# A change to a kernel

A Trainium2 kernel in raw Bass. Each change is traced through the code before it is run; then its result is given, and at the end why.

## The inputs

From the reference program:

~~~python
D_MODEL = 1024
BATCH = 1
SEQ = 512
DEPTH = 1
MEM_LEN = 256
RET_HEADS = 4
RET_HEAD_DIM = 128
RET_WIDTH = RET_HEADS * RET_HEAD_DIM
DIFF_HEADS = 4
DIFF_HALF_DIM = 64
DIFF_V_DIM = 2 * DIFF_HALF_DIM
DIFF_WIDTH = DIFF_HEADS * DIFF_V_DIM
MIX_WIDTH = RET_WIDTH + DIFF_WIDTH
IN_COLS = 4 * RET_WIDTH + 3 * DIFF_WIDTH
MEM_HEADS = 4
MEM_HEAD_DIM = D_MODEL // MEM_HEADS
D_FF = 2816
CHUNK = 128
Q_BLOCK = 128
EPS = 1e-6
NEG_BIG = -1e30
NEG_INF = -1e30
BIG = 1e30
NSA_HEADS = 16
NSA_GROUPS = 4
NSA_HPG = NSA_HEADS // NSA_GROUPS
NSA_DH = 64
NSA_SCALE = NSA_DH ** -0.5
CMP_BLOCK = 32
CMP_STRIDE = 16
CMP_HIDDEN = 128
SEL_BLOCK = 64
SEL_TOPK = 16
N_LOCAL_FORCED = 2
WINDOW = 512
SEL_QBLOCK = 32
WIN_QBLOCK = 128
ML_HEADS = 4
ML_DH = 128
ML_CHUNK = 64
CONV_WIDTH = 4
MEM_DH = 128
MEM_SCALE = MEM_DH ** -0.5
D_FF_2 = -(-8 * D_MODEL // (3 * 256)) * 256
N_BRANCH = 3
NSA_Q = NSA_HEADS * NSA_DH
NSA_KV = NSA_GROUPS * NSA_DH
ML_W = ML_HEADS * ML_DH
def setup_inputs(seed=0):
    out = dict(first_inputs(seed))
    for name, value in second_inputs(seed + 1).items():
        if name != "x":
            out[name + "_2"] = value
    return out
def setup_inputs(seed=0):
    import zlib
    import numpy as np
    out = dict(_drawn_inputs(seed))
    spreads = {}
    factors = {'norm_ffn1': 3.304,
     'ret_norm': 5.545,
     'diff_q_norm': 4.184,
     'diff_k_norm': 4.155,
     'diff_norm': 3.497,
     'norm_mem_q': 8.0,
     'norm_mem_kv': 8.0,
     'mem_q_norm': 8.0,
     'mem_k_norm': 8.0,
     'norm_ffn2': 6.054,
     'cmp_pe_k_2': 64.0,
     'ml_conv_b_2': 28.545,
     'g_mem_2': 5.377,
     'cmp_w1_k_2': 5.018,
     'cmp_w2_k_2': 5.064,
     'cmp_pe_v_2': 8.0,
     'ml_head_g_2': 8.0}
    for name, (base, spread) in spreads.items():
        noise = np.random.default_rng([zlib.crc32(name.encode()), seed]).standard_normal(out[name].shape)
        drawn = base * np.exp(spread * noise) if base else spread * noise
        out[name] = __import__('jax').numpy.asarray(drawn.astype(out[name].dtype))
    for name, factor in factors.items():
        out[name] = (out[name] * factor).astype(out[name].dtype)
    return out
~~~

## The kernel

This version passes the check below. Parts that the changes do not touch are left out, as marked.

~~~python
from contextlib import ExitStack, contextmanager
import numpy as np
import concourse.bass as bass
from concourse import mybir
F32 = mybir.dt.float32
F32R = mybir.dt.float32r
ACT = mybir.ActivationFunctionType
ALU = mybir.AluOpType
AX = mybir.AxisListType
P = 128
D = 1024
T = 512
M = 256
KD = D // P
# ... lines 15 to 17 left out
KF = FF // P
# ... lines 19 to 27 left out
CHUNKS = (4, 7, 4, 7)
# ... lines 29 to 46 left out
NORM = dict(stats=1, free3=1, rcp=1, roots=1, spreads=1, h32s=KD, hhis=KD, hlos=KD)
RAW = dict(stats=1, free3=1, rcp=1, roots=1, spreads=1, hhis=KD, hlos=KD)
QUERY_RAW = dict(stats=1, free3=1, hhis=KD, hlos=KD)
# ... lines 50 to 52 left out
PRE2 = dict(stats=1, free3=2, rcp=1, roots=1, spreads=2, h32s=KD, hhis=KD, hlos=KD, xs=KD)
# ... lines 54 to 57 left out
FFN_DOWN = dict(products=DOWN, splits=DOWN, highs=DOWN, hhis=KF, hlos=KF, squares=KD, sums=KD - 1,
                longer=len(LONGER), **{f"free{b}": 1 for b in range(8)})
OUT_X = dict(products=8, splits=8, highs=8, hhis=KD, hlos=KD, xs=8, squares=8, sums=8)
OUT_Z = dict(products=8, splits=8, highs=8, hhis=KD, hlos=KD, free0=4, free1=4, squares=KD, sums=KD - 1)
# ... lines 62 to 64 left out
MIX = dict(products=36, splits=36, highs=36, free0=8, free1=8, free2=7, free3=2, free4=25, free5=25, free6=18, free7=8,
           strips=4, decays=4, scores=48, stats=17, spreads=16, sqs=16, rcp=16, rinv=16, normed=16, negmax=16, exps=32,
           dve=63, wholes=8, probs=16, turned=16, outs=8, gated=3, cats=4, hhis=KD, hlos=KD, plows=3, xs=8, squares=KD, sums=KD - 1,
# ... lines 68 to 73 left out
MEMA = dict(products=16, splits=16, highs=16, free0=4, free1=4, free2=4, free4=4, free5=4, free6=8, free7=4, stats=4,
            spreads=4, sqs=8, rcp=4, rinv=4, normed=4, scores=8, negmax=8, dve=20, probs=8, turned=8, outs=8, hhis=KD,
            hlos=KD, plows=3, xs=8, squares=KD, sums=KD - 1, cleared=1)
# ... lines 77 to 108 left out
CAT = dict(hhis=16, hlos=16)
MERGE = dict(products=6, splits=6, highs=6, free0=3, free1=3, dve=2)
STREAM = [
# ... lines 112 to 115 left out
    (KD, MERGE, [8, 8, 8, 4, 8, 4]), (1, OUT_Z, [8] * 8),
# ... lines 117 to 124 left out
class Counts:
    def __init__(self):
        self.base = {**{f"free{b}": 1 for b in range(8)}, "cats": 1, "xs": 1}
        self.turn, self.events = None, {}
    def at(self, name, more=0):
        value = self.base.get(name, 0) + more
        if self.turn is not None and self.events.get(name, 0):
            value = self.turn * self.events[name] + value
        return value
    def past(self, events, turns=1):
        for name, k in events.items():
            self.base[name] = self.base.get(name, 0) + k * turns
        for slot, k in slot_loads(events):
            self.base[f"loads{slot}"] = self.base.get(f"loads{slot}", 0) + k * turns
    @contextmanager
    def turns(self, engine, turns, events):
        with engine.Fori(0, turns) as i:
            self.turn = i
            self.events = {**events, **{f"loads{s}": k for s, k in slot_loads(events)}}
            yield i
        self.turn, self.events = None, {}
        self.past(events, turns)
def build(nc, xT, memT, mem2T, par, con, tab, headtab, w8, w7, w4, gatew, cmpw1, cmpw2, outT):
    with ExitStack() as ctx:
# ... lines 149 to 154 left out
        bank = [ctx.enter_context(nc.psum_tensor(f"bank{b}", [P, 512], F32)) for b in range(8)]
        x = sb("x", KD, T)
        hhi, hlo = sbr("hhi", KD, T), sbr("hlo", KD, T)
        def twofold(name, *shape):
            with nc.sbuf_tensor(name + "_r", [P, *shape], F32R) as rounded:
                pass
            return sb(name, *shape), rounded
        hid, hid_r = twofold("hid", KF, T)
        with nc.sbuf_tensor("bigr", [P, KD, T], F32R) as bigr:
            pass
        big = sb("big", KD * T)
# ... lines 166 to 184 left out
        sc = sb("sc", 2, T)
        ex = sb("ex", 3, T)
# ... lines 187 to 193 left out
        big8 = big[:, :].rearrange("p (k t) -> p k t", k=KD)
        stores = [(bigr[:, 0:4, :], bigr[:, 4:8, :]), (hhi, hlo)]
        w1c = big[:, :].rearrange("p (l h) -> p l h", l=CMP_L)
        sq = sc
# ... lines 198 to 202 left out
        exs = [ex[:, 0, :], ex[:, 1, :], ex[:, 2, :], o_sb[:, 0, :]]
# ... lines 204 to 206 left out
        scs = (sc[:, 0, :], sc[:, 1, :], hid[:, 12, :], hid[:, 13, :])
        kc_both = hid_r[:, 15, 0:GROUPS * 64].rearrange("p (g a) -> p g a", g=GROUPS)
# ... lines 209 to 214 left out
        row_parts = (hid_r[0:4, 18, :], hid_r[0:4, 20, :])
        PTr = hid[:, 8:12, :]
        vd = hid[:, 12:16, :]
        vr = big8[:, 0:4, :]
        km = big8[:, 4:8, :]
# ... lines 220 to 224 left out
        scm = (sc[:, 0, :], sc[:, 1, :], hid[:, 16, :], hid[:, 17, :])
        exm = (ex[:, 0, :], ex[:, 1, :], ex[:, 2, :], hid[:, 20, :])
        decay = hid[:, 18, :]
        v_gated, gate_decay = big8[:, 0:TT, :], big8[:, TT:2 * TT, :]
        quarter = tables_r[:, 0:2 * TT * P].rearrange("p (c k n) -> p c k n", c=2, k=TT)
        memory_parts = (hid_r[:, 16:20, :].rearrange("p (c a) (b n) -> p c (a b) n", c=2, n=P), parts[0], parts[1])
# ... lines 231 to 237 stand in the diff
        memt = memh_r[:, :, :].rearrange("p (a b) m -> p a (b m)", b=2)
        mix_high = [vs_r[:, :], var_r[:, :], hid_r[:, 21, :], hid_r[:, 12, :], hid_r[:, 16, :], hid_r[:, 17, :],
                    hid_r[:, 20, :], hid_r[:, 13, :]]
        mix_low = [hid_r[:, k, :] for k in range(KD)]
        third = PT_r[:, :, :].rearrange("p (c a) (b n) -> p c (a b) n", c=2, n=P)
        cat_high = [qs_r[:, 0, :], qs_r[:, 1, :], ks_r[:, 0, :], ks_r[:, 1, :], vs_r[:, :], o_r[:, 0, :], o_r[:, 1, :],
                    var_r[:, :], memt[:, 0, :], memt[:, 1, :], *(PT_r[:, k, :] for k in range(TT)), memt[:, 2, :], memt[:, 3, :]]
        cat_low = [hid_r[:, k, :] for k in range(16)]
# ... lines 246 to 257 left out
        q_heads = ((qs_r[:, 0, :], qs_r[:, 1, :], vs_r[:, :], hid_r[:, 6, :]),
                   (silu_r[:, 2, :], hid_r[:, 14, :], hid_r[:, 21, :], hid_r[:, 7, :]))
        k_parts = ((ks_r, silu_r[:, 0:2, :]), (bigr[:, 4:6, :], bigr[:, 6:8, :]))
        v_sparse = big8[:, 0:TT, :]
# ... lines 262 to 283 left out
        products = sem("panel_products")
# ... lines 285 to 299 left out
        hlos = sem("h_low_parts")
# ... lines 301 to 313 left out
        dves = sem("vector_steps")
# ... lines 315 to 317 left out
        hhis = sem("h_high_parts")
# ... lines 319 to 341 left out
        def _(sp):
            n = Counts()
            panel = {8: 0, 7: 0, 4: 0}
            source = {8: w8, 7: w7, 4: w4}
            before = RING
            for phase, (turns, events, ktiles) in enumerate(STREAM):
                c = slots_used(len(ktiles))
                per = {k: ktiles.count(k) for k in set(ktiles)}
                first = 0
# ... lines 351 to 440 left out
                if phase == 0:
# ... lines 442 to 445 left out
                    first = 1
# ... lines 447 to 463 left out
        def _(pool):
# ... lines 465 to 479 left out
            def split(nth, j, product=None, kt=KD, load=1, halves=False, pieces=1, pair=None):
                if product != "act":
                    pool.wait_ge(loaded[j], 16 * n.at(f"loads{j}", load))
# ... lines 483 to 488 left out
                if halves:
                    pool.tensor_tensor(low[:, 0:4, :], w[:, 0:4, :], high[:, 0:4, :].bitcast(F32),
                                       ALU.subtract).then_inc(longer, 1)
# ... lines 492 to 498 left out
                pool.tensor_tensor(low, w, high.bitcast(F32), ALU.subtract).then_inc(splits, 1)
# ... lines 500 to 509 left out
            def ffn_split(nth, made, pair=None):
                high, low = ((parts[nth] if pair is None else pair)[:, c, :, :] for c in range(2))
                pool.wait_ge(highs, made + nth + 1)
                pool.tensor_tensor(low, slot[nth][:, :, :], high.bitcast(F32), ALU.subtract).then_inc(splits, 1)
# ... lines 514 to 530 left out
            def out_product(events):
                cleared_before_turns()
                for q in range(KD):
                    split(q, q % RING, "act")
                    if q >= 2:
                        add_square(q - 2, q % 2)
                add_square(6, 0)
                n.past(events)
# ... lines 539 to 542 left out
            def memory_split(p, base):
                high, low = (memory_parts[p % 3][:, c, :, :] for c in range(2))
                pool.wait_ge(highs, base + p + 1)
                pool.tensor_tensor(low, slot[p % RING][:, :, :], high.bitcast(F32), ALU.subtract).then_inc(splits, 1)
# ... lines 547 to 555 left out
            for a, k in enumerate(LATE[3:]):
                pool.wait_ge(hhis, n.at("hhis", LATE.index(k) + 1))
                pool.tensor_tensor(mix_low[k], hid[:, k, :], mix_high[k].bitcast(F32), ALU.subtract).then_inc(plows, 1)
# ... lines 559 to 571 left out
            for a in range(3):
                pool.wait_ge(hhis, n.at("hhis", a + 4))
                pool.tensor_tensor(cross_low[:, a + 3, :], hid[:, a + 3, :], cross_high[:, a + 3, :].bitcast(F32),
                                   ALU.subtract).then_inc(plows, 1)
# ... lines 576 to 594 left out
            pool.tensor_tensor(gate_low[:, :, :], gate_w[:, :, :], gate_high[:, :, :].bitcast(F32), ALU.subtract).then_inc(gate_lows, 1)
# ... lines 596 to 613 left out
            with n.turns(pool, KD, MERGE):
                for q in range(6):
# ... lines 616 to 618 left out
                    pool.tensor_tensor(low, slot[q][:, 0:kt, :], high.bitcast(F32), ALU.subtract).then_inc(splits, 1)
# ... lines 620 to 625 left out
            for k in range(TAIL):
                pool.wait_ge(dves, n.at("dve", k + 1))
                pool.tensor_tensor(x[:, k, :], x[:, k, :], big8[:, k, :], ALU.add).then_inc(xs, 1)
        @block.tensor
        def _(pe):
            n = Counts()
            def panel(j, out, moving, stationary_tokens=False, k0=0, ks_=KD, start=True, stop=True, load=1):
                pe.wait_ge(loaded[j], 16 * n.at(f"loads{j}", load))
                if stationary_tokens:
                    for t in range(moving.shape[2] // P):
                        for k in range(ks_):
                            mm = pe.matmul(out(t), moving[:, k, t * P:(t + 1) * P], slot[j][:, k, :],
                                           start=(k == 0), stop=(k == ks_ - 1))
                else:
                    for k in range(ks_):
                        mm = pe.matmul(out, slot[j][:, k, :], moving[:, k0 + k, :],
                                       start=(start and k == 0), stop=(stop and k == ks_ - 1))
                mm.then_inc(products, 1)
            def h_panel(nth, out, stationary_tokens=False, ready=None, between=None, moving=(hhi, hlo),
                        kt=KD, start=True, stop=True, halves=None):
                high, low = (parts[nth % 2][:, c, :, :] for c in range(2))
                mhi, mlo = moving
                if halves is not None:
                    pe.wait_ge(longer, n.at("longer", halves + 1))
                else:
                    pe.wait_ge(splits, n.at("splits", nth + 1))
                if stationary_tokens:
                    for t in range(TT):
                        tokens = slice(t * P, (t + 1) * P)
                        if t >= 1 and between is not None:
                            between(t)
                        for k in range(KD):
                            pe.matmul(out(t), mhi[:, k, tokens], high[:, k, :], start=(k == 0), stop=False)
                            pe.matmul(out(t), mhi[:, k, tokens], low[:, k, :], start=False, stop=False)
                            mm = pe.matmul(out(t), mlo[:, k, tokens], high[:, k, :], start=False, stop=(k == KD - 1))
                else:
                    for k in range(kt):
                        if ready is not None:
                            pe.wait_ge(hhis, ready - kt + k + 1)
                        if halves is not None and k == 4:
                            pe.wait_ge(splits, n.at("splits", nth + 1))
                        pe.matmul(out, high[:, k, :], mhi[:, k, :], start=(start and k == 0), stop=False)
                        pe.matmul(out, low[:, k, :], mhi[:, k, :], start=False, stop=False)
                    for k in range(kt):
                        if ready is not None:
                            pe.wait_ge(hlos, ready - kt + k + 1)
                        mm = pe.matmul(out, high[:, k, :], mlo[:, k, :], start=False, stop=(stop and k == kt - 1))
                        if between is not None:
                            between(k)
                mm.then_inc(products, 1)
# ... lines 676 to 701 left out
            def tile_columns(k, freed=0):
                if k == 0:
                    emptied(3, freed)
# ... lines 705 to 724 left out
            def raw_high(nth, each=None):
# ... lines 726 to 728 left out
                for k in range(KD):
                    pe.wait_ge(hhis, n.at("hhis", k + 1))
                    pe.matmul(bank[nth][:, :], high[:, k, :], hhi[:, k, :], start=(k == 0), stop=False)
                    pe.matmul(bank[nth][:, :], low[:, k, :], hhi[:, k, :], start=False, stop=False)
                    if each is not None:
                        each(k)
            def raw_low(nth, a=0, b=KD, pair=None):
                for k in range(a, b):
                    pe.wait_ge(hlos, n.at("hlos", k + 1))
                    mm = pe.matmul(bank[nth][:, :], (parts[nth] if pair is None else pair)[:, 0, k, :], hlo[:, k, :], start=False, stop=(k == KD - 1))
# ... lines 739 to 757 left out
            def branches_turn():
# ... lines 759 to 770 left out
                for k in range(KD):
                    pe.wait_ge(hhis, n.at("hhis", k + 1))
                    for u, pair in enumerate((parts[0], entrance_parts)):
                        high, low = (pair[:, c, k, :] for c in range(2))
                        pe.matmul(bank[u][:, :], high, hhi[:, k, :], start=(k == 0), stop=False)
                        pe.matmul(bank[u][:, :], low, hhi[:, k, :], start=False, stop=False)
# ... lines 777 to 782 left out
                raw_low(1, 0, 4, entrance_parts)
                norm_spread()
                raw_low(1, 4, KD, entrance_parts)
# ... lines 786 to 792 left out
            def ffn(first_half, memory=False):
# ... lines 794 to 796 left out
                h_panel(2, bank[4][:, :])
                emptied(5)
                h_panel(3, bank[5][:, :])
                n.past(FFN_UP)
                with n.turns(pe, KF // 2 - 1, FFN_UP):
                    for u in range(2):
                        emptied(4 * u)
                        h_panel(2 * u, bank[4 * u][:, :])
                        emptied(4 * u + 1)
                        h_panel(2 * u + 1, bank[4 * u + 1][:, :])
# ... lines 807 to 809 left out
                for c, k in enumerate(CHUNKS):
                    for m in range(KD):
                        if c == 0:
                            emptied(m)
                        h_panel(c * KD + m, bank[m][:, :], ready=None if m else n.at("hlos", sum(CHUNKS[:c + 1])),
                                moving=stores[c % 2], kt=k, start=(c == 0), stop=(c == len(CHUNKS) - 1),
                                halves=LONGER.index(c * KD + m) if c * KD + m in LONGER else None)
                n.past(FFN_DOWN)
            def out_product(events):
                for m in range(KD):
                    if "xs" in events and m >= 2:
                        pe.wait_ge(xs, n.at("xs", m - 1))
                    elif "xs" in events:
# ... lines 823 to 829 stand in the diff
                emptied(b, k // 2)
                for a in range(len(lhs)):
                    mm = pe.matmul(bank[b][:, 0:width], lhs[a], rhs[a], start=(a == 0), stop=(a == len(lhs) - 1))
                mm.then_inc(scores, 1)
            def turn_probs(k, tile, source, p):
                pe.wait_ge(probs, n.at("probs", p))
                emptied(6, k)
                for b in range(tile):
                    mm = pe.transpose(bank[6][:, b * P:(b + 1) * P], source[:, b * P:(b + 1) * P], ident)
# ... lines 839 to 888 left out
            h_done = n.at("hlos")
            def values(p, banks, ready=None):
                q, (high, low) = p % 4, (parts[p % 2][:, c, :, :] for c in range(2))
                pe.wait_ge(splits, n.at("splits", p + 1))
                for t in range(TT):
# ... lines 894 to 897 left out
                    for j in range(2):
                        k = 2 * q + j
                        if ready is not None and t == 0:
                            pe.wait_ge(hhis, ready - KD + k + 1)
                        pe.matmul(out, hhi[:, k, tokens], high[:, j::2, :], start=(q == 0 and j == 0), stop=False)
                        pe.matmul(out, hhi[:, k, tokens], low[:, j::2, :], start=False, stop=False)
                for t in range(TT):
                    tokens = slice(t * P, (t + 1) * P)
                    out = bank[banks[t]][:, :].rearrange("p (h c) -> p h c", h=HEADS)
                    for j in range(2):
                        k = 2 * q + j
                        if ready is not None and t == 0:
                            pe.wait_ge(hlos, ready - KD + k + 1)
                        mm = pe.matmul(out, hlo[:, k, tokens], high[:, j::2, :], start=False, stop=(q == 3 and j == 1))
                mm.then_inc(products, 1)
            def dense(p, a, b):
# ... lines 914 to 921 left out
                for m in range(a, b):
                    k = m // 2 if m < 16 else m - 16
                    if p < 28:
                        moving = (hhi if m < 16 else hlo)[:, k, :]
                    else:
                        moving = (mix_high if m < 16 else mix_low)[k]
                    mm = pe.matmul(out, (low if m < 16 and m % 2 else high)[:, k, :], moving,
# ... lines 929 to 1073 left out
            def late(p, a, b, low_parts=False):
# ... lines 1075 to 1078 left out
                for t in range(a, b):
                    k = LATE[t]
                    if low_parts:
                        if k < 3:
                            pe.wait_ge(hlos, n.at("hlos", k + 1))
# ... lines 1084 to 1090 left out
            def last_tile(p, k, nth):
# ... lines 1092 to 1095 left out
                pe.wait_ge(hlos, n.at("hlos", 4 if nth == 1 else KD))
# ... lines 1097 to 1122 left out
            def query(p, a, b):
# ... lines 1124 to 1137 left out
                for m in range(a, b):
# ... lines 1139 to 1141 left out
                    elif p == 0:
                        pe.wait_ge(hlos, h_done - KD + k + 1)
# ... lines 1144 to 1182 left out
            def finished(p, a, b, low_parts=False):
# ... lines 1184 to 1187 left out
                for k in range(a, b):
                    if low_parts:
                        if k < 3:
                            pe.wait_ge(hlos, n.at("hlos", k + 1))
# ... lines 1192 to 1283 left out
            def double_columns(c, last):
                if last:
                    pe.wait_ge(*((gsquares, n.at("gsquares", KD)) if c else (squares, n.at("squares"))))
                    source = (sq, gsq)[c][:, 1, :]
                else:
                    pe.wait_ge(*((gsums, n.at("gsums", KD - 2)) if c else (sums, n.at("sums"))))
                    source = (ssum, gsum)[c]
# ... lines 1291 to 1437 left out
            def woven(first, count, piece):
                while count:
# ... lines 1440 to 1442 left out
                    first, count = first + b - a, count - (b - a)
# ... lines 1444 to 1628 left out
            def second_query(p, a, b):
# ... lines 1630 to 1633 left out
                for m in range(a, b):
                    k = m // 2 if m < 16 else m - 16
                    mm = pe.matmul(out, (low if m < 16 and m % 2 else high)[:, k, :], (hhi if m < 16 else hlo)[:, k, :],
# ... lines 1637 to 1677 left out
            def first_gate(a, b):
# ... lines 1679 to 1681 left out
                for m in range(a, b):
                    k = m // 2 if m < 16 else m - 16
                    mm = pe.matmul(bank[0][:, :], parts[0][:, 1 if m < 16 and m % 2 else 0, k, :],
                                   (hhi if m < 16 else hlo)[:, k, :], start=(m == 0), stop=(m == 23))
# ... lines 1686 to 1699 left out
            cat_highs, cat_lows = n.at("hhis"), n.at("hlos")
            n.past(CAT)
            def merge_panel(q, first=False):
# ... lines 1703 to 1705 left out
                if q % 2 == 0:
                    moving = [(hhi[:, k, :], hlo[:, k, :]) for k in range(KD)]
                else:
                    k0, kt = ((0, 8), (8, 4), (12, 4))[j]
                    moving = list(zip(cat_high, cat_low))[k0:k0 + kt]
                for k, (mhi, mlo) in enumerate(moving):
                    if first and q % 2:
# ... lines 1713 to 1715 left out
                for k, (mhi, mlo) in enumerate(moving):
                    if first and q % 2:
                        pe.wait_ge(hlos, cat_lows + k0 + k + 1)
                    mm = pe.matmul(bank[q % 2][:, :], high[:, k, :], mlo, start=False, stop=(k == len(moving) - 1))
# ... lines 1720 to 1722 left out
            n.past(MERGE)
            with n.turns(pe, KD - 1, MERGE):
                for q in range(6):
                    merge_panel(q)
            out_product(OUT_Z)
# ... lines 1728 to 1733 left out
        def _(act):
# ... lines 1735 to 1743 left out
            def square(k, parity, source):
                if k >= 2 or n.base.get("sums", 0):
                    act.wait_ge(sums, n.at("sums", k - 1))
                act.activation(sq[:, parity, 0:source.shape[1]], source, ACT.Square).then_inc(squares, 1)
            def tile_square(k, source):
                if k >= 2:
                    act.wait_ge(taken, n.at("taken", k - 1))
                act.activation(sq[:, k % 2, :], source, ACT.Square).then_inc(squares, 1)
# ... lines 1752 to 1767 left out
            def head_square(k, half, source, read):
                act.wait_ge(stats, n.at("stats", read))
                act.activation(sqh[:, half, 0:source.shape[1]], source, ACT.Square).then_inc(sqs, 1)
            def copy(out, source, b, scale=1.0):
                act.activation(out, source, ACT.Copy, scale=scale).then_inc(free[b], 1)
            def high_part(nth, j, product, load=1, kt=KD):
                act.wait_ge(loaded[j], 16 * n.at(f"loads{j}", load))
# ... lines 1775 to 1786 stand in the diff
                square_of(KD - 2)
                if following:
                    act.wait_ge(splits, n.at("splits", KD))
                    act.wait_ge(loaded[0], 16 * n.at("loads0", 1 + KD // RING))
                    act.wait_ge(products, n.at("products", KD - 1))
                    act.activation(parts[0][:, 0, :, :], slot[0][:, :, :], ACT.Copy).then_inc(highs, 1)
                    act.wait_ge(hlos, n.at("hlos", KD))
                    act.wait_ge(loaded[1], 16 * n.at("loads1", 1 + KD // RING))
                    act.activation(entrance_parts[:, 0, :, :], slot[1][:, :, :], ACT.Copy).then_inc(highs, 1)
                square_of(KD - 1)
                n.past(events)
# ... lines 1798 to 1800 left out
            def z_square(k):
# ... lines 1802 to 1804 left out
            def raw_tile(k, g):
                act.activation(hhi[:, k, :], x[:, k, :], ACT.Copy, scale=params[:, g + k:g + k + 1]).then_inc(hhis, 1)
            def up_turn(last, first=False):
                for u in range(2):
                    if u == 0 and not first:
                        high_part(2, 2, 1)
                    elif u and not last:
                        high_part(4, 0, 3, load=2)
                    act.wait_ge(free[4 * u], n.at(f"free{4 * u}", 1))
                    act.activation(silu[:, u, :], ex[:, u, :], ACT.Silu).then_inc(silus, 1)
                    if u == 0:
                        high_part(3, 3, 2)
                    elif not last:
                        high_part(5, 1, 4, load=2)
            def ffn_up(panel_first=False):
                if panel_first:
                    high_part(2, 2, 1)
# ... lines 1822 to 1824 left out
                if not panel_first:
                    high_part(2, 2, 1)
# ... lines 1827 to 1831 left out
                for part in EARLY:
                    last = part == EARLY[-1]
                    with n.turns(act, part[0] - (part == EARLY[0]), FFN_UP):
# ... lines 1835 to 1837 left out
                    for k in part[1]:
                        act.activation(stores[0][0][:, k, :], hid[:, k, :], ACT.Copy).then_inc(hhis, 1)
# ... lines 1840 to 1848 left out
            def z_square_down(m):
                act.wait_ge(products, n.at("products", DOWN - KD + m + 1))
                square(m, m % 2, bank[m][:, :])
                copy(big8[:, m, :], bank[m][:, :], m)
            def ffn_down(square_of, memory=False, begin=None):
                def hidden_highs(c, since=0, until=None):
                    k0 = sum(CHUNKS[:c])
                    for k in range(since, until or CHUNKS[c]):
                        act.activation(stores[c % 2][0][:, k, :], hid[:, k0 + k, :], ACT.Copy).then_inc(hhis, 1)
                high_part(0, 0, -1, kt=CHUNKS[0])
                high_part(1, 1, 0, kt=CHUNKS[0])
                n.past(CLEAR)
                for q in range(2, DOWN):
                    high_part(q, q % RING, q - 1, load=1 + q // RING, kt=CHUNKS[q // KD])
# ... lines 1863 to 1880 left out
                    if q == 3 * KD and begin is not None:
                        act.wait_ge(hlos, n.at("hlos", sum(CHUNKS[:2])))
                        act.wait_ge(mems, n.at("mems"))
                        act.activation(mem_high, memh[:, :, :], ACT.Copy).then_inc(mem_highs, 1)
                    if q >= DOWN - 6:
                        square_of(q - DOWN + 6)
                if begin is not None:
                    begin(0, n.at("products", DOWN), n.at("highs", DOWN), DOWN // RING)
                    square_of(6)
                    begin(1, n.at("products", DOWN), n.at("highs", DOWN), DOWN // RING)
                    square_of(7)
                else:
                    for k in range(6, KD):
                        square_of(k)
                n.past(FFN_DOWN)
            def memory_high(p, done, made, more=0):
                if p == 0:
                    act.wait_ge(hlos, n.at("hlos", KF))
                act.wait_ge(loaded[p % RING], 16 * n.at(f"loads{p % RING}", more + 2 + p // RING * 2))
                act.wait_ge(products, done + p - 2)
                act.activation(memory_parts[p % 3][:, 0, :, :], slot[p % RING][:, :, :], ACT.Copy).then_inc(highs, 1)
# ... lines 1902 to 1907 left out
            def exponential(k, width):
                act.wait_ge(negmaxs, n.at("negmax", k + 1))
                act.activation(ex[:, k % 3, 0:width], sc[:, k % 2, 0:width], ACT.Exp, bias=negmax[:, k % 2:k % 2 + 1],
# ... lines 1911 to 1916 left out
            for u in range(2):
                high_part(u, u, None)
# ... lines 1919 to 1930 left out
            def next_highs(first, until):
                for p in range(first, until):
# ... lines 1933 to 1939 left out
            for k in range(KD):
                act.wait_ge(h32s, n.at("h32s", k + 1))
                act.activation(hhi[:, k, :], h32[:, k, :], ACT.Copy).then_inc(hhis, 1)
# ... lines 1943 to 1959 left out
            for f in range(2):
                for t in range(MT):
                    b, at = 2 * f + t, 4 * f + 2 * t
                    act.activation(km[:, b, 0:M], bank[b][:, 0:M], ACT.Copy, scale=root_ms[:, at:at + 1])
# ... lines 1964 to 2000 left out
            def high_tile(k, high=hhi):
                act.activation(high[:, k, :], hid[:, k, :], ACT.Copy).then_inc(hhis, 1)
            def mixed_tile(k):
                act.activation(mix_high[k], hid[:, k, :], ACT.Copy).then_inc(hhis, 1)
# ... lines 2005 to 2076 left out
            act.activation(third[:, 0, :, :], slot[30 % RING][:, :, :], ACT.Copy).then_inc(highs, 1)
# ... lines 2078 to 2098 left out
            act.activation(third[:, 0, :, :], slot[38 % RING][:, :, :], ACT.Copy).then_inc(highs, 1)
# ... lines 2100 to 2127 left out
            for h in range(HEADS):
# ... lines 2129 to 2145 left out
                if last:
                    for p in (10, 11):
                        act.wait_ge(loaded[p % RING], 16 * n.at(f"loads{p % RING}", 1 + p // RING))
                        act.activation(cross_parts[p][:, 0, :, :], slot[p % RING][:, :, :], ACT.Copy).then_inc(highs, 1)
# ... lines 2150 to 2158 left out
            for c in range(2):
                act.wait_ge(outs, n.at("outs", 7 + c))
                act.activation(cross_high[:, 6 + c, :], bank[(7, 2)[c]][:, :], ACT.Copy).then_inc(hhis, 1)
# ... lines 2162 to 2184 left out
            for k in range(KD):
                act.wait_ge(h32s, n.at("h32s", k + 1))
                act.activation(hhi[:, k, :], h32[:, k, :], ACT.Copy).then_inc(hhis, 1)
# ... lines 2188 to 2196 left out
            act.activation(gate_high[:, :, :], gate_w[:, :, :], ACT.Copy).then_inc(gate_highs, 1)
# ... lines 2198 to 2236 left out
            def query_or_key(c, ahead=0):
                g, p, pair, b = c // 3, c if c < 3 else c + 4, key_or_pair(c), PANEL_BANK[c]
                act.wait_ge(products, n.at("products", ahead + p + 1))
                for odd in range(2):
                    half = slice(64 * odd, 64 * odd + 64)
                    if pair is None:
                        mm = act.activation(k_parts[g % 2][odd][half, 0, :], bank[b][half, :], ACT.Copy, scale=-1.0)
                    else:
                        mm = act.activation(q_heads[g % 2][2 * pair + odd][half, :], bank[b][half, :], ACT.Copy, scale=64 ** -0.5)
# ... lines 2246 to 2249 left out
            act.activation(pebias[:, 0:1], bank[3][:, bias_at:bias_at + 1], ACT.Copy).then_inc(acts, 1)
# ... lines 2251 to 2253 left out
            act.activation(pebias[:, 1:2], bank[6][:, bias_at:bias_at + 1], ACT.Copy).then_inc(acts, 1)
# ... lines 2255 to 2261 left out
            act.activation(kc_parts[:, :, 0, :], bank[3][:, 0:all_n].rearrange("p (g b) -> p g b", g=GROUPS),
                           ACT.Copy).then_inc(kc_highs, 1)
            n.past(CMP)
            def key_twins(c):
                b, (first, second) = PANEL_BANK[c], k_parts[c // 3 % 2]
                act.wait_ge(free[b], n.at(f"free{b}", earlier(c) + 1))
                act.dma_start(first[64:P, :, :].bitcast(F32), first[0:64, :, :].bitcast(F32)).then_inc(twins, 16)
# ... lines 2269 to 2328 left out
            def output_gate(i):
                nth = 3 * i + 2
                act.wait_ge(products, n.at("products", nth + 4 + 1))
                act.activation(sc[:, i % 2, :], bank[nth % 2][:, :], ACT.Sigmoid).then_inc(free[nth % 2], 1)
# ... lines 2333 to 2340 left out
            def gated_high(p):
                if p == 6:
                    act.wait_ge(splits, n.at("splits", 6))
                high_part(p, p % RING, p - 1, load=1 + p // RING)
# ... lines 2345 to 2383 left out
            def merge_high(q, product, load=1):
                kt = (8, 8, 8, 4, 8, 4)[q]
                act.wait_ge(loaded[q], 16 * n.at(f"loads{q}", load))
                act.wait_ge(products, n.at("products", product))
                act.activation(merge_parts[q][:, 0, 0:kt, :], slot[q][:, 0:kt, :], ACT.Copy).then_inc(highs, 1)
            def branch_high(k):
                act.activation(cat_high[k], hid[:, k, :], ACT.Copy).then_inc(hhis, 1)
            for h in range(HEADS):
# ... lines 2392 to 2408 left out
                if h == HEADS - 3:
                    act.wait_ge(splits, n.at("splits", HEADS))
                    merge_high(0, HEADS - 1, 2)
                if h == HEADS - 2:
                    merge_high(1, HEADS, 2)
                place_pair(h, 1)
            for k in range(4, 10):
                branch_high(k)
            merge_high(2, HEADS + 1, 2)
            second_out(HEADS - 1)
            n.past(MEM2)
            act.wait_ge(free[7], n.at("free7"))
# ... lines 2421 to 2428 stand in the diff
                        if j == 0:
                            merge_high(3, 0)
                    act.wait_ge(products, n.at("products", 2 * j + 1))
                    act.wait_ge(free[1], n.at("free1", j) if j < 1 else n.at("free1", j - 1))
# ... lines 2433 to 2450 stand in the diff
                raw_tile(k, G_PREF2)
                act.activation(hid[:, k, :], x[:, k, :], ACT.Square).then_inc(squares, 1)
            n.past(ADD_Z)
            ffn_up()
            ffn_down(z_square_down)
            column_root_made()
            n.past(ADD_Z_LAST)
        @block.vector
        def _(dve):
# ... lines 2460 to 2471 left out
            def scaled(out, source, gain, width=T):
                return dve.scalar_tensor_tensor(out, source, gain, rinv[:, 0:width], ALU.mult, ALU.mult)
# ... lines 2474 to 2480 left out
            def tile(a, k):
                return a[:, bass.ds(k, 1), :].rearrange("p a t -> p (a t)")
            def low_part(c, k):
# ... lines 2484 to 2486 left out
                dve.tensor_tensor(low, hid[:, at, :], high.bitcast(F32), ALU.subtract).then_inc(hlos, 1)
            def memory_square(k):
                dve.wait_ge(msteps, n.at("msteps", 1))
                dve.tensor_tensor(sc[:, 0, 0:M], tile(memh, k), tile(memh, k), ALU.mult).then_inc(msteps, 1)
                dve.wait_ge(msteps, n.at("msteps", 2))
                return dve.tensor_tensor(ssum[:, 0:M], ssum[:, 0:M], sc[:, 0, 0:M], ALU.add)
            def raw_low(k, g, more=0):
                dve.wait_ge(hhis, n.at("hhis", more + k + 1))
                dve.scalar_tensor_tensor(hlo[:, k, :], x[:, k, :], params[:, g + k:g + k + 1], hhi[:, k, :].bitcast(F32),
                                         ALU.mult, ALU.subtract).then_inc(hlos, 1)
            def ffn_up(loads=None):
# ... lines 2498 to 2503 left out
                for turns, early in EARLY:
                    first = loads and not done
                    with n.turns(dve, turns, {**FFN_UP, "msteps": 2} if first else FFN_UP) as i:
                        for u in range(2):
                            dve.wait_ge(products, n.at("products", 2 * u + 1))
                            dve.tensor_tensor(ex[:, u, :], bank[4 * u][:, :], rinv[:, :], ALU.mult).then_inc(free[4 * u], 1)
# ... lines 2510 to 2515 left out
                            if first and u == 0:
                                memory_square(i).then_inc(msteps, 1)
                    if first:
                        memory_square(turns).then_inc(msteps, 1)
                        n.past({"msteps": 2})
                        memory_square(turns + 1).then_inc(msums, 1)
                        n.past({"msteps": 2})
                    done += turns
# ... lines 2524 to 2531 left out
            def ffn_down(memory_gain=None, into_x=True, double=False, keys=None):
# ... lines 2533 to 2537 left out
                if keys is not None:
                    dve.wait_ge(mem_highs, 1)
                    dve.tensor_tensor(mem_low, memh[:, :, :], mem_high.bitcast(F32), ALU.subtract).then_inc(mem_lows, 1)
# ... lines 2541 to 2552 left out
            def low_parts(source):
                for k in range(KD):
                    dve.wait_ge(hhis, n.at("hhis", k + 1))
                    dve.tensor_tensor(hlo[:, k, :], source[:, k, :], hhi[:, k, :].bitcast(F32),
                                      ALU.subtract).then_inc(hlos, 1)
            def out_x():
                n.past(CLEAR)
                low_parts(hid)
# ... lines 2561 to 2564 left out
            def masked_scores(k, width, mask, b_more=0, s_more=0):
# ... lines 2566 to 2568 left out
                dve.tensor_tensor_reduce(sc[:, k % 2, 0:width], bank[b][:, 0:width], mask, 1.0, -3e38,
# ... lines 2570 to 2573 left out
            def normalise(k, width, gate=None, d_more=0, e_more=0, buffers=(ex[:, 0, :], ex[:, 1, :], ex[:, 2, :])):
# ... lines 2575 to 2610 left out
            for k in range(KD):
                dve.wait_ge(hhis, n.at("hhis", k + 1))
                dve.tensor_tensor(hlo[:, k, :], h32[:, k, :], hhi[:, k, :].bitcast(F32), ALU.subtract).then_inc(hlos, 1)
# ... lines 2614 to 2635 left out
            def spread_scaled(v, tile, copied, count):
                dve.wait_ge(copied, count)
# ... lines 2638 to 2667 left out
            def mixed_low(k, nth, count=1):
                dve.wait_ge(hhis, n.at("hhis", nth))
                dve.tensor_tensor(mix_low[k], hid[:, k, :], mix_high[k].bitcast(F32), ALU.subtract).then_inc(hlos, count)
            def low_tile(k, nth, count=1, high=hhi, low=hlo):
                dve.wait_ge(hhis, n.at("hhis", nth))
                dve.tensor_tensor(low[:, k, :], hid[:, k, :], high[:, k, :].bitcast(F32), ALU.subtract).then_inc(hlos, count)
# ... lines 2674 to 2790 left out
            for c in range(2):
                dve.wait_ge(hhis, n.at("hhis", 7 + c))
                b = (7, 2)[c]
                dve.tensor_tensor(cross_low[:, 6 + c, :], bank[b][:, :], cross_high[:, 6 + c, :].bitcast(F32),
                                  ALU.subtract).then_inc(free[b], 1)
# ... lines 2796 to 2812 left out
            for k in range(KD + 2):
                if k < KD:
                    scaled(h32[:, k, :], x[:, k, :], gain[:, k:k + 1]).then_inc(h32s, 1)
                if k >= 2:
                    dve.wait_ge(hhis, n.at("hhis", k - 1))
                    dve.tensor_tensor(hlo[:, k - 2, :], h32[:, k - 2, :], hhi[:, k - 2, :].bitcast(F32),
                                      ALU.subtract).then_inc(hlos, 1)
# ... lines 2820 to 2839 left out
            dve.tensor_tensor(lf_r[:, 2, :, :], lf[:, 0, :, :], lf[:, 3, :, :], ALU.subtract).then_inc(dves, 1)
            dve.wait_ge(dves, n.at("dve", 2))
            dve.tensor_tensor(lf_r[:, 0, :, :], lf[:, 1, :, :], lf_r[:, 2, :, :].bitcast(F32), ALU.subtract).then_inc(dves, 1)
# ... lines 2843 to 2846 left out
            dve.tensor_tensor(rows[0:4, 0, :], bank[6][0:4, :], rows[0:4, 2, :], ALU.subtract).then_inc(free[6], 1)
# ... lines 2848 to 2860 left out
            def query_low(c):
                g, pair, b = c // 3, key_or_pair(c), PANEL_BANK[c]
                dve.wait_ge(qkhighs, n.at("qkhighs", c + 1))
                for odd in range(2):
# ... lines 2865 to 2870 left out
                    last = dve.scalar_tensor_tensor(low, bank[b][half, :], scale, high.bitcast(F32), ALU.mult, ALU.subtract)
# ... lines 2872 to 2881 left out
            dve.tensor_tensor(kc_parts[:, :, 1, :], bank[3][:, 0:GROUPS * CMP_N].rearrange("p (g b) -> p g b", g=GROUPS),
                              kc_parts[:, :, 0, :].bitcast(F32), ALU.subtract).then_inc(free[3], 1)
            n.past(CMP)
            done[0] = 0
            def compressed_front(g):
# ... lines 2887 to 2898 left out
                for b, count in zip(CBANKS[g], CFREED[g]):
                    dve.wait_ge(free[b], n.at(f"free{b}", count + 1))
            def compressed_maxima():
                s = step(dve.tensor_reduce(cmx, c16, AX.X, ALU.max))
                dve.wait_ge(dves, n.at("dve", s))
                dve.tensor_tensor(c16, c16, cmx.unsqueeze(2).to_broadcast([P, 16, CMP_N]), ALU.subtract).then_inc(cmps, 1)
# ... lines 2905 to 2943 left out
            dve.tensor_tensor(row_parts[1], rows[0:4, 1, :], row_parts[0].bitcast(F32), ALU.subtract).then_inc(row_splits, 1)
# ... lines 2945 to 2975 left out
            def gate_exponents(i):
# ... lines 2977 to 2979 left out
                for j in range(TT):
                    w = T - j * P
                    step(dve.scalar_tensor_tensor(gate_decay[:, j, 0:w], bank[2][:, j * P:T], acol[:, i, j:j + 1],
                                                  tables[:, K_CAUST:K_CAUST + w], ALU.subtract, ALU.subtract))
# ... lines 2984 to 2989 left out
            def gated_product(i):
# ... lines 2991 to 2994 left out
                dve.scalar_tensor_tensor(hid[:, 8 + i, :], bank[7][:, :], params[:, at:at + 1], sc[:, i % 2, :], ALU.mult,
# ... lines 2996 to 3032 left out
                memory_probs(h, 0)
                memory_probs(h, 1)
                if h + 1 < HEADS:
                    memory_maxima(h + 1, 0)
                    memory_maxima(h + 1, 1)
            n.past(MEM2)
            for k in range(16):
# ... lines 3040 to 3047 stand in the diff
                    if j == 1:
                        dve.wait_ge(free[1], n.at("free1", 2))
# ... lines 3050 to 3056 stand in the diff
                dve.sem_inc(free[3], 1)
                dve.reciprocal(ms[:, 0:4], ms[:, 0:4]).then_inc(rcp, 1)
                dve.wait_ge(spreads, n.at("spreads", 1))
                for k in range(KD + ahead):
                    if k < KD:
                        dve.scalar_tensor_tensor(z[:, k, :], z[:, k, :], params[:, g + k:g + k + 1], bank[7][:, :],
# ... lines 3063 to 3065 left out
                        if a == elsewhere and elsewhere:
                            dve.wait_ge(xs, n.at("xs", elsewhere))
                        dve.wait_ge(dves, n.at("dve", a + 1))
                        dve.tensor_tensor(x[:, a, :], x[:, a, :], z[:, a, :], ALU.add).then_inc(xs, 1)
                dve.sem_inc(free[7], 1)
                for k in range(KD if following is not None else 0):
# ... lines 3072 to 3078 stand in the diff
            ffn_down(into_x=False)
            add_z(big8, G_POSTF2, ADD_Z_LAST, KD, elsewhere=TAIL)
TOTAL = {"xs": 1 + 2 * KD + 3 * KD}
def _panels(np_, w, cols, k0=0, k1=None):
    w = w[k0:k1]
    a = w.reshape(w.shape[0] // P, P, w.shape[1])
    return [np_.ascontiguousarray(a[:, :, c].transpose(1, 0, 2)) for c in cols]
# ... lines 3086 to 3205 left out
~~~

## The check

Each version is built for the chip and then run in the instruction-level simulator with its race detector on. The run must end, and the outputs must be finite and agree with the reference within bounds. A version can fail by a data race, a semaphore race, a deadlock, NaN or inf, wrong values, a read of memory that it has not written, or a refusal by the build. The simulator fills memory that was never written with NaN and refuses most reads of bytes that still belong to an earlier tile.

## Change 1, to the kernel above

~~~diff
--- before.py
+++ after.py
@@ -231,7 +231,7 @@
         mem_high, mem_low = (hid_r[:, 4 * c:4 * c + 4, :].rearrange("p a (b m) -> p (a b) m", b=2) for c in range(2))
         merge_parts = (parts[0], parts[1], parts[0], quarter, parts[1], quarter)
         cross_high, cross_low = hid_r[:, 8:16, :], hid_r[:, 0:8, :]
-        entrance_parts = bigr[:, 0:4, :].rearrange("p (c a) (b n) -> p c (a b) n", c=2, n=P)
+        entrance_parts = hid_r[:, 8:12, :].rearrange("p (c a) (b n) -> p c (a b) n", c=2, n=P)
         cross_parts = {10: bigr[:, 0:4, :].rearrange("p (c a) (b n) -> p c (a b) n", c=2, n=P),
                        11: hid_r[:, 16:20, :].rearrange("p (c a) (b n) -> p c (a b) n", c=2, n=P)}
         cross_bank = [0, 1, 4, 1, 0, 1, 0, 1]
@@ -823,7 +823,7 @@
                         emptied(m)
                     else:
                         emptied(m % 2, m // 2)
-                    h_panel(m, bank[m % 2][:, :], ready=None if m else n.at("hlos", KD))
+                    h_panel(m, bank[m % 2][:, :], ready=None if m else n.at("hlos", KD), moving=(bigr, hlo))
                 n.past(events)
             def scores_of(k, lhs, rhs, width):
                 b = 4 + k % 2
@@ -1775,12 +1775,9 @@
                 if product is not None:
                     act.wait_ge(products, n.at("products", product))
                 act.activation(parts[nth % 2][:, 0, 0:kt, :], slot[j][:, 0:kt, :], ACT.Copy).then_inc(highs, 1)
-            def out_product(source, written, count, events, square_of, freed=0, following=False):
-                for q in range(2):
-                    high_part(q, q, freed + q)
+            def out_product(source, written, count, events, square_of, following=False):
                 act.wait_ge(written, count)
-                for k in range(KD):
-                    act.activation(hhi[:, k, :], source[:, k, :], ACT.Copy).then_inc(hhis, 1)
+                act.activation(bigr[:, KD - 1, :], source[:, KD - 1, :], ACT.Copy).then_inc(hhis, 1)
                 for q in range(2, KD):
                     high_part(q, q % RING, q - 1, load=1 + q // RING)
                     square_of(q - 2)
@@ -2421,8 +2418,13 @@
             for k in range(10, 16):
                 branch_high(k)
             n.past(CAT)
-            def merge_turn(first=False, last=False):
+            def merged_high(tiles, source):
+                act.wait_ge(dves, n.at("dve"))
+                act.activation(tiles, source, ACT.Copy).then_inc(hhis, 1)
+            def merge_turn(first=False, tiles=None):
                 for j in range(3):
+                    if j == 1 and not first:
+                        merged_high(*tiles)
                     if j < 2:
                         if not (first and j == 0):
                             merge_high(2 * j + 2, (1, 2)[j])
@@ -2433,18 +2435,17 @@
                     act.activation(silu[:, j, :], bank[0][:, :], ACT.Sigmoid).then_inc(free[0], 1)
                     if j == 1:
                         merge_high(5, 4)
-                        if not last:
-                            merge_high(0, 3, load=2)
-                    if j == 2 and not last:
+                        merge_high(0, 3, load=2)
+                    if j == 2:
                         merge_high(1, 5, load=2)
             merge_turn(first=True)
             n.past(MERGE)
-            with n.turns(act, KD - 2, MERGE):
-                merge_turn()
-            merge_turn(last=True)
+            with n.turns(act, KD - 2, MERGE) as i:
+                merge_turn(tiles=tuple(a[:, bass.ds(i, 1), :].rearrange("p a t -> p (a t)") for a in (bigr, big8)))
+            merge_turn(tiles=(bigr[:, KD - 2, :], big8[:, KD - 2, :]))
             n.past(MERGE)
             n.past(CLEAR)
-            out_product(big8, dves, n.at("dve"), OUT_Z, z_square, freed=-2, following=True)
+            out_product(big8, dves, n.at("dve"), OUT_Z, z_square, following=True)
             column_root_made()
             for k in range(KD):
                 act.wait_ge(xs, n.at("xs", k + 1))
@@ -3040,8 +3041,15 @@
                 dve.wait_ge(hhis, n.at("hhis", k + 1))
                 dve.tensor_tensor(cat_low[k], hid[:, k, :], cat_high[k].bitcast(F32), ALU.subtract).then_inc(hlos, 1)
             n.past(CAT)
-            with n.turns(dve, KD, MERGE) as i:
+            def merged_low(k):
+                dve.wait_ge(hhis, n.at("hhis", k + 1))
+                dve.tensor_tensor(hlo[:, k, :], big8[:, k, :], bigr[:, k, :].bitcast(F32), ALU.subtract).then_inc(hlos, 1)
+            def merge_turn(merged, last=False):
                 for j in range(3):
+                    if last and j == 2:
+                        dve.wait_ge(products, n.at("products", 5))
+                        for k in range(4):
+                            merged_low(k)
                     dve.wait_ge(free[0], n.at("free0", j + 1))
                     dve.wait_ge(products, n.at("products", 2 * j + 2))
                     dve.tensor_tensor(ex[:, j, :], silu[:, j, :], bank[1][:, :], ALU.mult).then_inc(free[1], 1)
@@ -3050,7 +3058,11 @@
                         dve.tensor_tensor(sc[:, 0, :], ex[:, 0, :], ex[:, 1, :], ALU.add).then_inc(dves, 1)
                 dve.wait_ge(free[1], n.at("free1", 3))
                 dve.wait_ge(dves, n.at("dve", 1))
-                dve.tensor_tensor(tile(big8, i), sc[:, 0, :], ex[:, 2, :], ALU.add).then_inc(dves, 1)
+                dve.tensor_tensor(merged, sc[:, 0, :], ex[:, 2, :], ALU.add).then_inc(dves, 1)
+            with n.turns(dve, KD - 1, MERGE) as i:
+                merge_turn(tile(big8, i))
+            merge_turn(big8[:, KD - 1, :], True)
+            n.past(MERGE)
             def add_z(z, g, events, ahead, following=None, elsewhere=0):
                 dve.wait_ge(stats, n.at("stats", 1))
                 mean_step(dve.tensor_scalar(ms[:, 0:4], bank[3][:, 0:4], 1.0 / D, EPS, ALU.mult, ALU.add))
@@ -3072,7 +3084,8 @@
                     raw_low(k, following)
                 n.past(events)
             n.past(CLEAR)
-            low_parts(big8)
+            for k in range(4, KD):
+                merged_low(k)
             n.past(OUT_Z)
             add_z(hid, G_POST2, ADD_Z, 1, G_PREF2)
             ffn_up()
~~~

### Trace

1. The hunks, in order.
 - `entrance_parts` moves from `bigr[:, 0:4, :]` to `hid_r[:, 8:12, :]`.
 - PE `out_product` takes `moving=(bigr, hlo)` in place of `(hhi, hlo)`.
 - ACT `out_product` loses the two `high_part` calls and the eight copies into `hhi`. It now copies only tile 7, from `source` into `bigr`.
 - ACT `merge_turn` gains `merged_high` at j = 1 (waits `dves`, raises `hhis`), and the `last` guards on `merge_high(0, ...)` and `merge_high(1, ...)` go.
 - The ACT loop passes `bigr` and `big8` tiles i, and the last turn passes tile 6.
 - DVE gains `merged_low` (waits `hhis`, writes `hlo`, raises `hlos`). Its loop becomes 7 turns plus one written out, with low parts 0 to 3 inside the last turn.
 - DVE `low_parts(big8)` becomes `merged_low` for 4 to 7.

2. `entrance_parts`: are the bytes of `hid` 8 to 11 free?
 - During the merge `cat_low = [hid_r[:, k, :] for k in range(16)]` occupies them.
 - The ACT write comes after `act.wait_ge(products, n.at("products", KD - 1))` counted past MERGE, so every merge panel has completed.
 - `add_z(hid, ...)` and the later `hid[:, k, :]` squares use k = 0 to 7 only.
 - PE reads the pair in `branches_turn`, which feeds banks 0 and 1 ahead of panels 2 and 3 of the FFN. The FFN's writes into `hid` 8 and up belong to later turns.
 - The Pool lines that make the low half are left out, but nothing printed conflicts.

3. Weight highs prefetched in the last turn: does the count still agree?
 - One turn raises `highs` for q = 2, 3, 4, 5, then 0 and 1 of the next, six in all. In the last turn the final two are OUT_Z panels 0 and 1.
 - `load=2` in the MERGE count is the next load of slots 0 and 1. The removed code took the same load as load 1 of OUT_Z.
 - `parts[0]` was last read by q = 2, so `products` 3 frees it. `parts[1]` was last read by q = 4, so 5 frees it.
 - Removed 2, added 2: the total holds.

4. The `dves` and `hhis` values on ACT.
 - MERGE has `dve=2`. In the loop with i = 0 the base holds one past turn, so `n.at("dve")` is base + 2, the end of turn 0, and tile 0 is taken. At i = 3 it is base + 8 and tile 3. At i = 5 it is base + 12 and tile 5.
 - The written-out last turn waits base + 14 and takes tile 6. `out_product` waits base + 16 and takes tile 7.
 - `hhis` rises once for each of tiles 0 to 7, eight in all, matching `hhis=KD` in OUT_Z. MERGE names no `hhis`, so bases do not move in the loop. This closes.

5. Could ACT and DVE wait on each other?
 - ACT at j = 1 of turn t waits for DVE to finish turn t - 1, which needs only signals that ACT gave in turn t - 1 and PE's products for that turn.
 - DVE in the last turn waits `products` 5, raised by q = 4. Bank 0 for it is freed by ACT's j = 1 sigmoid.
 - DVE then waits `hhis` 1 to 4, raised in turns 1 to 4. No cycle appears.

6. Is `hlo` free when `merged_low(0..3)` writes it?
 - The even merge panels read `(hhi[:, k, :], hlo[:, k, :])`, and q = 4 is the last of these.
 - `dve.wait_ge(products, n.at("products", 5))` comes after its last matmul, and the Trainium skill's tensor engine page states that matmuls complete in program order. Tiles 4 to 7 are written later still.

7. PE's new moving operand.
 - `bigr` is F32R, [P, 8, 512], and is sliced like `hhi`. Panel 0 waits on `hhis` and `hlos` tile by tile, and panels 1 to 7 follow it in order.
 - The next printed write to those bytes is the FFN's `stores[0]`, after `add_z`. The old entrance write into them is the one moved in step 2. No race is seen.

8. Where do `bigr` and `big8` lie?
 - `with nc.sbuf_tensor("bigr", [P, KD, T], F32R) as bigr: pass` releases the space at once, and the next line is `big = sb("big", KD * T)`. Both are 8 × 512 × 4 = 16384 bytes per partition.
 - `twofold` uses the same idiom to give one space two dtypes.
 - So `bigr[:, k, :]` and `big8[:, k, :]` name the same bytes. The passing code fits this: the entrance write into `bigr` waited for `hlos` KD, the point at which `low_parts(big8)` had finished reading.

9. Following tile 0 with that aliasing.
 - DVE in turn 0 writes the full fp32 product sum m to `big8[:, 0, :]`.
 - ACT in turn 1 runs `act.activation(tiles, source, ACT.Copy)` with output `bigr[:, 0, :]` and input `big8[:, 0, :]`. Each element is replaced by its rounded value r(m), and the fp32 value is gone.
 - DVE waits on `hhis`, then runs `dve.tensor_tensor(hlo[:, k, :], big8[:, k, :], bigr[:, k, :].bitcast(F32), ALU.subtract)`. Both operands read r(m), and the result is exactly 0.

10. Is any copy of m kept elsewhere?
 - The sum comes from `sc[:, 0, :]` and `ex[:, 2, :]`, which the next turn overwrites. No printed line saves it.
 - Tile 3 follows the same course. For tile 7, `out_product` copies `source[:, KD - 1, :]` into `bigr[:, KD - 1, :]`, again in place, and `merged_low(7)` yields 0.
 - All eight tiles of `hlo` are zero, whatever the schedule.

11. What does that cost?
 - PE's `matmul(out, high[:, k, :], mlo[:, k, :])` adds nothing, so the output projection sees only the rounded merged activations. Previously `hhi` was a separate buffer and `big8` kept m, so `hlo` held m - r(m).
 - The result stays finite, and every wait is met.
 - The error enters z, which is normalised and added into x, then passes through the last FFN into the output.
 - The kernel keeps high and low parts through most printed products, the final FFN included, which suggests that the bounds are near fp32. The bounds themselves and the width of F32R are not printed, so it stays possible that this single rounding fits.

12. The remaining suspicion is other callers of the two `out_product` functions. Only the OUT_Z calls are printed. The OUT_X events exist, but no printed line calls with them.

13. Weighing: synchronisation, counts and space reuse close in steps 2 to 7. The one certain fault is step 9, the in-place rounding that makes every low part zero on every schedule. No race, hang or unwritten read precedes it. The forecast is finite but too coarse values, with some chance that the bounds absorb the rounding.

Verdict before the run: it gives wrong values (chance of passing: 30 in 100).

### Result

The version read memory that it had not written, or went out of bounds.

~~~text
RuntimeError: Attempt to read data for sbuf tensor big (id: 12) accessed memory that's potentially conflicting with
  - bigr (line 163, 
~~~

## Trying a fix

Steps 8 and 9 found it: `big` in the message is read through `big8` by `merged_low`, after `merged_high` wrote `bigr`, declared at line 163, over the same bytes. The message is cut after that line. The highs need separate space: `hid` 16 to 21, then `hhi` 6 and 7.

~~~diff
--- before.py
+++ after.py
@@ -233,4 +233,6 @@
         cross_high, cross_low = hid_r[:, 8:16, :], hid_r[:, 0:8, :]
         entrance_parts = hid_r[:, 8:12, :].rearrange("p (c a) (b n) -> p c (a b) n", c=2, n=P)
+        merged_r = hid_r[:, 16:22, :]
+        merged_highs = [*(merged_r[:, k, :] for k in range(KD - 2)), hhi[:, KD - 2, :], hhi[:, KD - 1, :]]
         cross_parts = {10: bigr[:, 0:4, :].rearrange("p (c a) (b n) -> p c (a b) n", c=2, n=P),
                        11: hid_r[:, 16:20, :].rearrange("p (c a) (b n) -> p c (a b) n", c=2, n=P)}
@@ -665,6 +667,7 @@
                         if halves is not None and k == 4:
                             pe.wait_ge(splits, n.at("splits", nth + 1))
-                        pe.matmul(out, high[:, k, :], mhi[:, k, :], start=(start and k == 0), stop=False)
-                        pe.matmul(out, low[:, k, :], mhi[:, k, :], start=False, stop=False)
+                        source = mhi[k] if isinstance(mhi, list) else mhi[:, k, :]
+                        pe.matmul(out, high[:, k, :], source, start=(start and k == 0), stop=False)
+                        pe.matmul(out, low[:, k, :], source, start=False, stop=False)
                     for k in range(kt):
                         if ready is not None:
@@ -824,5 +827,5 @@
                     else:
                         emptied(m % 2, m // 2)
-                    h_panel(m, bank[m % 2][:, :], ready=None if m else n.at("hlos", KD), moving=(bigr, hlo))
+                    h_panel(m, bank[m % 2][:, :], ready=None if m else n.at("hlos", KD), moving=(merged_highs, hlo))
                 n.past(events)
             def scores_of(k, lhs, rhs, width):
@@ -1778,5 +1781,5 @@
             def out_product(source, written, count, events, square_of, following=False):
                 act.wait_ge(written, count)
-                act.activation(bigr[:, KD - 1, :], source[:, KD - 1, :], ACT.Copy).then_inc(hhis, 1)
+                act.activation(merged_highs[KD - 1], source[:, KD - 1, :], ACT.Copy).then_inc(hhis, 1)
                 for q in range(2, KD):
                     high_part(q, q % RING, q - 1, load=1 + q // RING)
@@ -2424,5 +2427,5 @@
             def merge_turn(first=False, tiles=None):
                 for j in range(3):
-                    if j == 1 and not first:
+                    if j == 1 and tiles is not None:
                         merged_high(*tiles)
                     if j < 2:
@@ -2442,6 +2445,7 @@
             n.past(MERGE)
             with n.turns(act, KD - 2, MERGE) as i:
-                merge_turn(tiles=tuple(a[:, bass.ds(i, 1), :].rearrange("p a t -> p (a t)") for a in (bigr, big8)))
-            merge_turn(tiles=(bigr[:, KD - 2, :], big8[:, KD - 2, :]))
+                merge_turn(tiles=tuple(a[:, bass.ds(i, 1), :].rearrange("p a t -> p (a t)") for a in (merged_r, big8)))
+            merge_turn()
+            merged_high(merged_highs[KD - 2], big8[:, KD - 2, :])
             n.past(MERGE)
             n.past(CLEAR)
@@ -3044,5 +3048,5 @@
             def merged_low(k):
                 dve.wait_ge(hhis, n.at("hhis", k + 1))
-                dve.tensor_tensor(hlo[:, k, :], big8[:, k, :], bigr[:, k, :].bitcast(F32), ALU.subtract).then_inc(hlos, 1)
+                dve.tensor_tensor(hlo[:, k, :], big8[:, k, :], merged_highs[k].bitcast(F32), ALU.subtract).then_inc(hlos, 1)
             def merge_turn(merged, last=False):
                 for j in range(3):
~~~

`big8` now keeps the full sums until the subtractions. Tiles 0 to 5 round into `hid` 16 to 21, above `cat_low`; tiles 6 and 7 enter `hhi` only after `products` 5 of the last turn. The eight `hhis` keep their order, and no allocation is added. The risk is a left-out user of `hid` 16 to 21, or of `hid` 8 to 11 beside the moved entrance. Passing looks likely. Chance of passing: 77 in 100.

The patched version failed with a data race.

~~~text
RaceCondition: Single-core race (core 0)
WRITE(hid_r) without proper synchronization with prior op WRITE(hid) that updates slot4_loaded to 32, but this WRITE only waited on slot4_loaded >= 16. The prior op is SDMA packets on HWDGE queue of SP (qSPDynamicHW) engines 0,1,2,3,4,5,6,7,8,9,10,11,12,13,14,15 (#294 on engine 0).
Prior Instruction I-609 :  SP DMACopy out=[dt.float32@hid_set+8192:[[11264, 128], [1, 1024]], R64[SP_bcreg0_lo:SP_bcreg0_hi]] in=[dt.float32@w8_set:R[SP_tmp_607][[1024, 128], [1, 1024]], R64[SP_bcreg0_lo:SP_bcreg0_hi]] queue=qSPDynamicHW mode=Copy oob_is_err=True cce_op=AluOpType.bypass single_packet=False ant_dge_precooked=True  update:S[slot4_loaded]+=16
[cut]
~~~

### A second try, on top of the first

The first fault is gone; the patch chose occupied space. The message, cut at its end, has a `WRITE(hid_r)` race with an SP DMA at `hid_set+8192`. A row of 11264 is 22 tiles of 512, so 8192 starts tile 16, and 1024 elements cover tiles 16 and 17. The DMA raises `slot4_loaded` to 32: the merge's `slot[4]` lies there, and slot 5 likely beside it. The highs in `merged_r` overwrote a landing weight panel. The repair must supply eight tiles that no load or `cat_low` owns. Printed lines prove only `hhi`, whose last merge reader is q = 4. ACT has waited for `products` 5 in the last turn, so tiles 0 to 6 can be rounded there, letting DVE make lows 0 to 3 before that turn's sum. Only rounding one tile per turn is given up.

~~~diff
--- before.py
+++ after.py
@@ -233,6 +233,4 @@
         cross_high, cross_low = hid_r[:, 8:16, :], hid_r[:, 0:8, :]
         entrance_parts = hid_r[:, 8:12, :].rearrange("p (c a) (b n) -> p c (a b) n", c=2, n=P)
-        merged_r = hid_r[:, 16:22, :]
-        merged_highs = [*(merged_r[:, k, :] for k in range(KD - 2)), hhi[:, KD - 2, :], hhi[:, KD - 1, :]]
         cross_parts = {10: bigr[:, 0:4, :].rearrange("p (c a) (b n) -> p c (a b) n", c=2, n=P),
                        11: hid_r[:, 16:20, :].rearrange("p (c a) (b n) -> p c (a b) n", c=2, n=P)}
@@ -667,7 +665,6 @@
                         if halves is not None and k == 4:
                             pe.wait_ge(splits, n.at("splits", nth + 1))
-                        source = mhi[k] if isinstance(mhi, list) else mhi[:, k, :]
-                        pe.matmul(out, high[:, k, :], source, start=(start and k == 0), stop=False)
-                        pe.matmul(out, low[:, k, :], source, start=False, stop=False)
+                        pe.matmul(out, high[:, k, :], mhi[:, k, :], start=(start and k == 0), stop=False)
+                        pe.matmul(out, low[:, k, :], mhi[:, k, :], start=False, stop=False)
                     for k in range(kt):
                         if ready is not None:
@@ -827,5 +824,5 @@
                     else:
                         emptied(m % 2, m // 2)
-                    h_panel(m, bank[m % 2][:, :], ready=None if m else n.at("hlos", KD), moving=(merged_highs, hlo))
+                    h_panel(m, bank[m % 2][:, :], ready=None if m else n.at("hlos", KD))
                 n.past(events)
             def scores_of(k, lhs, rhs, width):
@@ -1781,5 +1778,5 @@
             def out_product(source, written, count, events, square_of, following=False):
                 act.wait_ge(written, count)
-                act.activation(merged_highs[KD - 1], source[:, KD - 1, :], ACT.Copy).then_inc(hhis, 1)
+                act.activation(hhi[:, KD - 1, :], source[:, KD - 1, :], ACT.Copy).then_inc(hhis, 1)
                 for q in range(2, KD):
                     high_part(q, q % RING, q - 1, load=1 + q // RING)
@@ -2422,11 +2419,6 @@
                 branch_high(k)
             n.past(CAT)
-            def merged_high(tiles, source):
-                act.wait_ge(dves, n.at("dve"))
-                act.activation(tiles, source, ACT.Copy).then_inc(hhis, 1)
-            def merge_turn(first=False, tiles=None):
+            def merge_turn(first=False):
                 for j in range(3):
-                    if j == 1 and tiles is not None:
-                        merged_high(*tiles)
                     if j < 2:
                         if not (first and j == 0):
@@ -2444,8 +2436,10 @@
             merge_turn(first=True)
             n.past(MERGE)
-            with n.turns(act, KD - 2, MERGE) as i:
-                merge_turn(tiles=tuple(a[:, bass.ds(i, 1), :].rearrange("p a t -> p (a t)") for a in (merged_r, big8)))
+            with n.turns(act, KD - 2, MERGE):
+                merge_turn()
             merge_turn()
-            merged_high(merged_highs[KD - 2], big8[:, KD - 2, :])
+            act.wait_ge(dves, n.at("dve"))
+            for k in range(KD - 1):
+                act.activation(hhi[:, k, :], big8[:, k, :], ACT.Copy).then_inc(hhis, 1)
             n.past(MERGE)
             n.past(CLEAR)
@@ -3048,5 +3042,5 @@
             def merged_low(k):
                 dve.wait_ge(hhis, n.at("hhis", k + 1))
-                dve.tensor_tensor(hlo[:, k, :], big8[:, k, :], merged_highs[k].bitcast(F32), ALU.subtract).then_inc(hlos, 1)
+                dve.tensor_tensor(hlo[:, k, :], big8[:, k, :], hhi[:, k, :].bitcast(F32), ALU.subtract).then_inc(hlos, 1)
             def merge_turn(merged, last=False):
                 for j in range(3):
~~~

`hhi` is owned by no weight load, and `products` 5 covers every even panel's read of it. ACT's copies wait only for the sum of tile 6, from the turn before, so DVE's wait for `hhis` 1 to 4 closes no cycle. ACT still raises `hhis` eight times. The remaining risk is the moved `entrance_parts` in `hid` 8 to 11, or a left-out count at the prefetched weights. Passing looks likely. Chance of passing: 85 in 100.

The patched version passed the check.

The run confirms that high parts in `hhi` cure both faults; nothing was run on a chip. Prefetched weights, early lows and the moved entrance stay; no hunk was tested alone. "Only rounding one tile per turn is given up" is too narrow: PE's `bigr` operand went too. The first try guessed `hid` 16 to 21 free; the lines that place the slots are left out, and the second message alone puts the load at tiles 16 and 17. The first message, cut, prints no reader: that it is `merged_low` follows from the code. "Overwrote a landing weight panel" overstates a race, which proves missing order alone.

## Why change 1 failed

The check's own rule decides the first fault: most reads of bytes that still belong to another tile are refused, this one among them. Before the change the rounded tile went to `hhi`, so `big8` kept the sum until its last read. By the code, a chip would have read the rounded value in both operands, making every finite `hlo` value 0; whether that exceeds the bounds was not run.

The first try's fault has its own rule: a write over a weight slot needs to be ordered with the load into it. Here such a wait alone would not do, since the merge loads slot 4 in every turn, and the rounded tiles have to last until the output projection.

The trace in hindsight. Step 13 went wrong: "no race, hang or unwritten read precedes it". Steps 8 and 9 had found the alias and the exact pair. They treated the bytes as one plain memory under two names and never tested the read of `big8` against the ownership rule printed under "The check". The result was therefore a refused read, not wrong values. The zero low parts follow from the code, but the run did not get as far as comparing outputs.

Step 8's use of `twofold` needed the same question: at each read, which name wrote those bytes last?

Step 12 was also too brief. PE `out_product` has an `if "xs" in events` branch, so `moving=(bigr, hlo)` would change an OUT_X use as well, while DVE's `out_x` calls `low_parts(hid)`, which subtracts `hhi`. No OUT_X call is printed and no run shows that effect. The patched version has the default `(hhi, hlo)` back.

To carry over. When a rounded copy is redirected into a buffer that shares its source's bytes under another name, list every later read of the source that comes before the bytes are written again under the source's name: in this simulator most such reads are refused, and by the code a residual computed from such a read on a chip would be zero.
